# A change to a kernel

A Trainium2 kernel in Tile. Each change is traced through the code before it is run; then its result is given, and at the end why.

## The inputs

From the reference program:

~~~python
D_MODEL = 1024
BATCH = 1
SEQ = 256
DEPTH = 1
MEM_LEN = 256
EXPAND = 2
D_MIX = EXPAND * D_MODEL
GLA_HEADS = 4
GLA_HEAD_K = 128
GLA_HEAD_V = 256
GLA_KEY_WIDTH = GLA_HEADS * GLA_HEAD_K
GLA_VAL_WIDTH = GLA_HEADS * GLA_HEAD_V
GLA_LOWRANK = 16
GLA_GATE_TAU = 16.0
HGRN_HEADS = 4
HGRN_HEAD_DIM = 128
HGRN_WIDTH = HGRN_HEADS * HGRN_HEAD_DIM
LB_FLOOR = 1e-30
XATTN_HEADS = 4
XATTN_HEAD_DIM = 128
XATTN_WIDTH = XATTN_HEADS * XATTN_HEAD_DIM
SPLIT_SIZES = (GLA_KEY_WIDTH, GLA_KEY_WIDTH, GLA_VAL_WIDTH, GLA_LOWRANK,
               HGRN_WIDTH, HGRN_WIDTH, HGRN_WIDTH,
               XATTN_WIDTH,
               D_MIX)
D_IN_PROJ = 6160
CHUNK = 16
NORM_EPS = 1e-6
N_META = 16
D_FF = 2816
EPS = 1e-6
FOURIER_GROUPS = 8
FOURIER_GROUP_DIM = 64
D_FOURIER = FOURIER_GROUPS * FOURIER_GROUP_DIM
D_SCONV = 512
SCONV_WIDTH = 3
DN_HEADS = 4
DN_HEAD_DIM = 128
D_DN = DN_HEADS * DN_HEAD_DIM
DN_CONV_WIDTH = 3
CHUNK_2 = 64
N_BRANCH = 3
_drawn_inputs = setup_inputs
def setup_inputs(seed=0):
    out = dict(first_inputs(seed))
    for name, value in second_inputs(seed + 1).items():
        if name != "x":
            out[name + "_2"] = value
    return out
def setup_inputs(seed=0):
    import zlib
    import numpy as np
    out = dict(_drawn_inputs(seed))
    spreads = {}
    factors = {'dn_norm_2': 3.82}
    for name, (base, spread) in spreads.items():
        noise = np.random.default_rng([zlib.crc32(name.encode()), seed]).standard_normal(out[name].shape)
        drawn = base * np.exp(spread * noise) if base else spread * noise
        out[name] = __import__('jax').numpy.asarray(drawn.astype(out[name].dtype))
    for name, factor in factors.items():
        out[name] = (out[name] * factor).astype(out[name].dtype)
    return out
~~~

## The kernel

This version passes the check below. Parts that the changes do not touch are left out, as marked.

~~~python
from contextlib import ExitStack
import numpy as np
import concourse.bass as bass
import concourse.tile as tile
from concourse import mybir
from concourse._compat import with_exitstack
F32 = mybir.dt.float32
F32R = mybir.dt.float32r
I32 = mybir.dt.int32
AF = mybir.ActivationFunctionType
ALU = mybir.AluOpType
AX = mybir.AxisListType
MUL, ADD, SUB = ALU.mult, ALU.add, ALU.subtract
P = 128
T1 = 256
NMETA = 16
T2 = T1 + NMETA
KD = 8
KF = 22
TPC = 8
NTILES = 2256
NCH = NTILES // TPC
EPS = 1e-6
HSCALE = 128.0 ** -0.5
LB_FLOOR = 1e-30
PV = {}
_n = 0
# ... lines 28 to 34 left out
NPV = _n
CM_NAMES = ["eye", "ones"] + [f"f{i}" for i in range(1, 6)] + ["ui", "li", "su", "sl"] + [
    f"b{i}" for i in range(1, 6)] + ["d16"]
CM = {n: i for i, n in enumerate(CM_NAMES)}
class Buf:
    n = 0
    def __init__(self, shape, dtype, kind):
        self.shape, self.dtype, self.kind = tuple(shape), dtype, kind
        self.cols = int(np.prod(shape[1:]))
        self.at = None
        Buf.n += 1
        self.id = Buf.n
        self.first = self.last = self.opener = self.pe = None
        self.wl, self.rl = [], []
    def ap(self):
        if self.at is None:
            self.at = self.make()
        a = self.at
        if len(self.shape) > 2:
            names = "abcd"[:len(self.shape) - 1]
            kw = {c: d for c, d in zip(names, self.shape[1:])}
            a = a.rearrange(f"p ({' '.join(names)}) -> p {' '.join(names)}", **kw)
        return a if self.shape[0] == P else a[0:self.shape[0]]
class View:
    def __init__(self, buf, p0, ix, chain, dtype):
        self.buf, self.p0, self.np_, self.ix, self.chain, self.dtype = buf, p0[0], p0[1], ix, chain, dtype
        self._m = None
    @property
    def shape(self):
        return (self.np_,) + self.ix.shape
    def _new(self, ix, step, p=None, dtype=None):
        return View(self.buf, p or (self.p0, self.np_), ix, self.chain + (step,), dtype or self.dtype)
    def __getitem__(self, key):
        key = key if isinstance(key, tuple) else (key,)
        a, b, _ = key[0].indices(self.np_)
        return self._new(self.ix[key[1:]], ("get", key), (self.p0 + a, b - a))
    def rearrange(self, pat, **kw):
        def parse(t):
            out, cur = [], None
            for w in t.replace("(", " ( ").replace(")", " ) ").split():
                if w == "(":
                    cur = []
                elif w == ")":
                    out.append(cur)
                    cur = None
                elif cur is None:
                    out.append([w])
                else:
                    cur.append(w)
            return out[1:]
        lhs, rhs = (parse(t) for t in pat.split("->"))
        size = dict(kw)
        for grp, d in zip(lhs, self.ix.shape):
            known = int(np.prod([size[c] for c in grp if c in size]))
            for c in grp:
                if c not in size:
                    size[c] = d // known
        names = [c for g in lhs for c in g]
        x = self.ix.reshape([size[c] for c in names])
        x = x.transpose([names.index(c) for g in rhs for c in g])
        x = x.reshape([int(np.prod([size[c] for c in g])) for g in rhs])
        return self._new(x, ("rearrange", pat, kw))
    def unsqueeze(self, ax):
        return self._new(np.expand_dims(self.ix, ax - 1), ("unsqueeze", ax))
    def to_broadcast(self, shape):
        return self._new(np.broadcast_to(self.ix, shape[1:]), ("to_broadcast", list(shape)))
    def bitcast(self, dt):
        return self._new(self.ix, ("bitcast", dt), dtype=dt)
    @property
    def mask(self):
        if self._m is None:
            b = np.zeros(self.buf.cols, np.uint8)
            b[self.ix.ravel()] = 1
            self._m = int.from_bytes(np.packbits(b).tobytes(), "big")
        return self._m
    def ap(self):
        a = self.buf.ap()
        for st in self.chain:
            if st[0] == "get":
                a = a[st[1]]
            elif st[0] == "rearrange":
                a = a.rearrange(st[1], **st[2])
            else:
                a = getattr(a, st[0])(st[1])
        return a
class KTiles:
    def __init__(self, tiles):
        self.tiles = tiles
    def __getitem__(self, key):
        if isinstance(key[1], int):
            return self.tiles[key[1]][(key[0],) + tuple(key[2:])]
        return KTiles([t[(key[0],) + tuple(key[2:])] for t in self.tiles[key[1]]])
def real(x):
    return x.ap() if isinstance(x, View) else x
class Op:
    light = False
class Program:
    LAT = {"pe": 200, "act": 145, "dve": 130, "sp": 0}
    SWITCH = 1300
    WINDOW = 800
    def __init__(self, slots):
        self.slots = slots
        self.ops = []
        self.bufs = []
        self.opened = {}
        self.bias = 0
        self.lead = False
    def buf(self, shape, dtype, kind=None, name=""):
        b = Buf(shape, dtype, kind)
        b.name = name
        self.bufs.append(b)
        return View(b, (0, shape[0]), np.arange(b.cols).reshape(shape[1:]), (), dtype)
# ... lines 147 to 150 left out
        o.lead = self.lead
        o.opens, o.bufs = [], []
        preds = {b: 0 for b in behind}
        preds.update((b, 1) for b in after)
# ... lines 155 to 209 left out
        order, cur, dma, best = [], None, 0, dict.fromkeys(t)
# ... lines 211 to 296 left out
    CLASSES = (16, 64, 272, 544, 1088)
    def place(self, slack=400):
        def width(b):
            return min((c for c in self.CLASSES if c >= b.cols), default=b.cols)
        slots = []
        for b in sorted((b for b in self.bufs if b.kind is None and b.first is not None),
                        key=lambda b: (-width(b), b.first)):
            fit = None
# ... lines 305 to 309 left out
            if fit is None:
                slots.append((width(b), []))
                fit = (0, 0, len(slots) - 1)
            slots[fit[2]][1].append((b.first, b.last))
            b.slot = f"slot{fit[2]}"
        return sum(w for w, _ in slots)
WARM = 10
GAP = 8
GAP2 = 10
LEAD = 1000
MIX = (4, 5, 6, 7, 0)
MIXK = ("st",) * 4 + ("sd",) * 2
MIXR = ((1, 2), (3, 8), (9, 10), (11,))
AHEAD = {"sd": 2, "st": 1}
EV = 1000
NLEAD = 0
SL = True
R2 = False
RF = False
NDH, NCQ = 2, 2
GKK = ("st", "sd", "sd", "sd")
N0 = 3
NL = (0, 1, 1)
CONV_LEAD = 400
CAPS = {"wraw": 4, "wh": 5, "wl": 5, "st": 4, "sd": 4}
SET_LNEXP = "natural_log_exp_and_others"
SET_SILU = "silu_and_others"
TC_KW = {}
TSET = {AF.Exp: SET_LNEXP, AF.Ln: SET_LNEXP, AF.Silu: SET_SILU, AF.Tanh: SET_SILU}
def _n(ap):
    r = 1
    for d in ap.shape[1:]:
        r *= int(d)
    return r
@with_exitstack
def kernel_body(ctx: ExitStack, tc: tile.TileContext, xT, memT, metaT, ws, pvd, wupd, cmd, dftd,
                      out, order, dbg=None):
    nc = tc.nc
    V, S, TE = nc.vector, nc.scalar, nc.tensor
    sbp = ctx.enter_context(tc.tile_pool(name="sb", bufs=1))
    psp = ctx.enter_context(tc.tile_pool(name="ps", bufs=1, space=bass.MemoryType.PSUM))
    drp = ctx.enter_context(tc.tile_pool(name="dr", bufs=1, space=bass.MemoryType.DRAM))
    WT = {"wraw": F32, "wh": F32R, "wl": F32R}
    slots = {}
    for k, n in CAPS.items():
        slots[k] = [sbp.tile([P, TPC * P], WT[k], name=f"{k}{i}", tag=f"{k}{i}") if k in WT else
                    psp.tile([P, 512], F32, name=f"{k}{i}", tag=f"{k}{i}") for i in range(n)]
    pr = Program(slots)
    def sb(shape, name, dt=F32, kind=None):
        return pr.buf(shape, dt, kind, name)
    def sbk(K, T, name, dt=F32):
        pairs = [sb([P, 2, T], name, dt) for _ in range(K // 2)]
        r = KTiles([pairs[k // 2][:, k % 2] for k in range(K)])
        r.pairs = pairs
        return r
    def bank(kind="sd"):
        return pr.buf([P, 512], F32, kind)
    def is_ap(x):
        return not isinstance(x, (int, float))
    def in_ps(*aps):
        return any(is_ap(a) and a.buf.kind in ("st", "sd") for a in aps)
    def emit(eng, call, reads, writes, dur, tset=None, behind=(), after=(), **kw):
        def fn():
            call(**{k: real(v) for k, v in kw.items() if v is not None})
        return pr.op(eng, fn, reads, writes, dur, tset, behind, after)
    def act(out, in_, func, scale=1.0, bias=0.0, accum=None, behind=()):
        dur = (51 if in_ps(in_) else 93) + 0.8334 * _n(in_) + 93 * (is_ap(scale) + is_ap(bias))
        return emit("act", S.activation, [in_, scale, bias], [out, accum], dur, TSET.get(func), behind,
                    out=out, in_=in_, func=func, bias=bias, scale=scale, accum_out=accum)
    def cpy(out, in_):
        return emit("act", S.copy, [in_], [out], (51 if in_ps(in_) else 93) + 0.8334 * _n(in_), out=out, in_=in_)
    def tt(out, a, b, op, behind=()):
        return emit("dve", V.tensor_tensor, [a, b], [out], 69 + _n(out) / 0.96, None, behind, out=out, in0=a, in1=b, op=op)
    def stt(out, a, s, b, op0, op1):
        return emit("dve", V.scalar_tensor_tensor, [a, s, b], [out], 69 + _n(out) / 0.96 + 61 * is_ap(s),
                    out=out, in0=a, scalar=s, in1=b, op0=op0, op1=op1)
    def ts(out, a, s1, op0, s2=None, op1=None):
        def fn():
            kw = {} if op1 is None else {"op1": op1}
            V.tensor_scalar(out=real(out), in0=real(a), scalar1=real(s1), scalar2=real(s2), op0=op0, **kw)
        return pr.op("dve", fn, [a, s1, s2], [out], 69 + _n(out) / (0.96 if in_ps(a) else 1.92) + 61 * is_ap(s1))
    def vcpy(out, in_):
        return emit("dve", V.tensor_copy, [in_], [out], 69 + _n(out) / (0.96 if in_ps(in_) else 1.92),
                    out=out, in_=in_)
    def recip(out, in_):
        return emit("dve", V.reciprocal, [in_], [out], 69 + 6.3 * _n(out), out=out, in_=in_)
    def reduce(out, in_, op):
        return emit("dve", V.tensor_reduce, [in_], [out], 69 + _n(in_) / 0.96, out=out, in_=in_, axis=AX.X, op=op)
    def pick(out, mask, data):
        return emit("dve", V.copy_predicated, [mask, data, out], [out], 69 + _n(out) / 0.96,
                    out=out, mask=mask, data=data)
    def mset(out, v):
        return emit("dve", V.memset, [], [out], 69 + _n(out) / 0.96, ap=out, constant=v)
    def dma(out, in_, behind=(), after=(), rate=360.0):
        n = _n(out) * int(out.shape[0]) * 4
        return emit("sp", nc.sync.dma_start, [in_], [out], n / rate, None, behind, after, out=out, in_=in_)
    def mm(ps, lhsT, rhs, start=True, stop=True, behind=()):
        o = emit("pe", TE.matmul, [lhsT, rhs], [ps], 4 * max(_n(rhs) / 2.4, _n(lhsT) / 2.4, 25) + 3,
                 None, behind, out=ps, lhsT=lhsT, rhs=rhs, start=start, stop=stop)
        o.light = False
        return o
    def mm3(ps, groups, start, stop):
        def fn():
            o = real(ps)
            for i, (a, b) in enumerate(groups):
                TE.matmul(o, real(a), real(b), start=start and i == 0, stop=stop and i == len(groups) - 1)
        return pr.op("pe", fn, [x for g in groups for x in g], [ps], len(groups) * (_n(ps) / 2.4 + 2.6))
    def mms(prods):
        def fn():
            for ps, a, b in prods:
                TE.matmul(real(ps), real(a), real(b), start=True, stop=True)
        dur = sum(4 * max(_n(b) / 2.4, _n(a) / 2.4) + 4 for _, a, b in prods)
        o = pr.op("pe", fn, [x for _, a, b in prods for x in (a, b)], [p[0] for p in prods], dur)
        o.light = True
        return o
    def tpose(ps, in_, ident):
        return emit("pe", TE.transpose, [in_, ident], [ps], max(100, _n(ps)) + 8, out=ps, in_=in_, identity=ident)
    stream = {"raw": {}, "n": 0}
    def load(c):
        while stream["n"] <= c:
            raw = sb([P, TPC * P], "wraw", F32, "wraw")
            n = 2 if stream["n"] < NDH else 1
            for i in range(n):
                sl = slice(i * TPC * P // n, (i + 1) * TPC * P // n)
                dma(raw[:, sl], ws[stream["n"]][:, sl])
            stream["raw"][stream["n"]] = raw
            stream["n"] += 1
# ... lines 437 to 454 left out
    pv = sb([P, NPV], "pv")
# ... lines 456 to 458 left out
    def pc(name, i=0):
        o, w = PV[name]
        return pv[:, o + i:o + i + 1]
# ... lines 462 to 466 left out
    c_one, c_eps, c_lhs, c_eps2 = (cst[:, i:i + 1] for i in range(4))
    lnexps, silus = [], []
    def warm(n, behind=()):
        ps = bank()[:, 0:P]
        for i in range(n):
            mm(ps, wu, wu, behind=behind)
    warm(WARM)
    def silu(out, in_):
        silus.append(act(out, in_, AF.Silu, behind=lnexps))
    def preload(tset):
        pr.op("act", lambda: None, [], [], 0, tset, [silus[-1]])
    def split(H, L, src):
        cpy(H, src)
        tt(L, src, H.bitcast(F32), SUB)
    def split_scaled(H, L, src, col, behind=()):
        act(H, src, AF.Copy, scale=col, behind=behind)
        stt(L, src, col, H.bitcast(F32), MUL, SUB)
    def group(nms, K, xH, xL, T, kinds=(), t0s=None):
        pss = [bank(k) for k in kinds or ["st"] * len(nms)]
        t0s = t0s or [0] * len(nms)
        for k in range(K):
            for ps, (name, m), t in zip(pss, nms, t0s):
                wH, wL = take(name, k, m)
                h, l = xH[:, k, t:], xL[:, k, t:]
                mm3(ps[:, :T - t], [(wL, h), (wH, h), (wH, l)], k == 0, k == K - 1)
        return [ps[:, :T - t] for ps, t in zip(pss, t0s)]
    def groupA(name, ms, K, xH, xL, T):
        return group([(name, m) for m in ms], K, xH, xL, T)
    def groupB(name, nb, K, xH, xL, ntt=2):
        pss = [bank("st") for _ in range(ntt)]
        for k in range(K):
            wH, wL = take(name, k, nb * 4, 4)
            for t, ps in enumerate(pss):
                a, b = xH[:, k, t * P:(t + 1) * P], xL[:, k, t * P:(t + 1) * P]
                mm3(ps, [(a, wL), (a, wH), (b, wH)], k == 0, k == K - 1)
        return pss
    class SumSq:
        def __init__(self, T, name, nlate=2):
            self.T, self.name, self.acc, self.n, self.late = T, name, None, 0, []
            self.first_late = KD - nlate
        def add(self, src, scale=1.0, lead=False):
            q = sb([P, self.T], self.name + "_q")
            self.n += 1
            if self.n > self.first_late:
                pr.bias, pr.lead = -LEAD, lead
            act(q, src, AF.Square, scale=scale)
            pr.bias, pr.lead = 0, False
            if self.n > self.first_late:
                self.late.append(q)
            elif self.acc is None:
                self.acc = q
            else:
                tt(self.acc, self.acc, q, ADD)
        def total(self):
            ps = bank()[:, :self.T]
            mm(ps, cmv("ones"), self.acc, True, not self.late)
            pr.bias = -LEAD
            for q in self.late:
                self.end = mm(ps, cmv("ones"), q, False, q is self.late[-1])
            pr.bias = 0
            return ps
    def rsqrt_le(out, ps, D, lbias=0.0, eps=None, lead=False):
        was, pr.bias, pr.lead = pr.bias, -LEAD if lead else 0, lead
        act(out, ps, AF.Ln, scale=1.0 / D, bias=c_eps if eps is None else eps)
        o = act(out, out, AF.Exp, scale=-0.5, bias=lbias)
        pr.bias, pr.lead = was, False
        return o
    def log_sigmoid(out, x, tmp):
        act(tmp, x, AF.Abs)
        act(tmp, tmp, AF.Exp, scale=-1.0)
        act(tmp, tmp, AF.Ln, bias=c_one)
        stt(out, x, 0.0, tmp, ALU.min, SUB)
    def sigmoid(out, x, tmp):
        log_sigmoid(out, x, tmp)
        act(out, out, AF.Exp)
    xH, xL = sbk(KD, T1, "xH", F32R), sbk(KD, T1, "xL", F32R)
    for k in range(0, KD, 2):
        dma(xr.pairs[k // 2], xT[:, k:k + 2])
        load(k // 2)
    for k in range(KD):
        split_scaled(xH[:, k], xL[:, k], xr[:, k], pc("norm", k))
    cm = sb([P, len(CM_NAMES), P], "cm")
    def cmv(n):
        return cm[:, CM[n]]
    wup = sb([16, 512], "wup")
    def token_stats(src, name, behind=()):
        acc2 = None
        for pair in src.pairs:
# ... lines 555 to 558 left out
            else:
                tt(acc2, acc2, sq, ADD)
        acc = sb([P, T1], name + "_acc")
        tt(acc, acc2[:, 0], acc2[:, 1], ADD)
        ps = bank()
        mm(ps[:, :T1], cmv("ones"), acc)
        r = sb([P, T1], name + "_r")
        rsqrt_le(r, ps[:, :T1], 1024)
        ps2 = bank()
        for t in range(2):
            mm(ps2[:, t:t + 1], acc[:, t * P:(t + 1) * P], cmv("ones")[:, 0:1])
        rc = sb([P, 2], name + "_rc")
        rsqrt_le(rc, ps2[:, 0:2], 1024)
# ... lines 572 to 581 left out
    for h, ps in enumerate(pss):
        tt(gk[:, h], ps, r1, MUL)
    (ps,) = groupA("glr", [0], KD, xH, xL, T1)
# ... lines 585 to 591 left out
        ps = bank()[:, :T1]
# ... lines 593 to 595 left out
    act(ga, ga, AF.Exp, scale=-1.0)
    act(ga, ga, AF.Ln, bias=c_one)
    tt(ga, gt, ga, ADD)
    act(ga, ga, AF.Exp, scale=-1.0 / 16.0)
    for h, ps in enumerate(groupA("gq", range(4), KD, xH, xL, T1)):
# ... lines 601 to 607 left out
        def half(x, b, n):
            return x.rearrange("p u (n two b) -> p u n two b", two=2, b=b)[:, :, :, n]
        def queries(x, b):
            return x.rearrange("p t h (n two b) -> p (t h) n two b", two=2, b=b)[:, :, :, 1]
# ... lines 612 to 627 left out
            def part(x, n):
                return x.rearrange("p u (n two) -> p u n two", two=2)[:, :, :, n:n + 1]
# ... lines 630 to 670 left out
    on = [None] * 16
# ... lines 672 to 674 left out
    def head_norm(pss, pt, cols, D, idx, both=None):
# ... lines 676 to 680 left out
        H, L = sb([P, T1], "hn_H", F32R), sb([P, T1], "hn_L", F32R)
# ... lines 682 to 686 left out
        for i, ps in enumerate(pss):
            o = sb([P, T1], "on")
# ... lines 689 to 703 left out
    def rounds(gens, width):
        live, gens = [], list(gens)
        while live or gens:
            if gens and len(live) < width:
                live.append(gens.pop(0))
            live = [g for g in live if next(g, live) is None]
# ... lines 710 to 732 left out
    for h, ps in enumerate(groupA("hf", range(4), KD, xH, xL, T1)):
# ... lines 734 to 737 left out
    act(hk, hk, AF.Exp, scale=-1.0)
# ... lines 739 to 741 left out
    for h, ps in enumerate(groupA("hq", range(4), KD, xH, xL, T1)):
# ... lines 743 to 748 left out
    hold = [pr.ops[-1]]
# ... lines 750 to 753 left out
    def parts3(a, b):
        return [(a[1], b[0]), (a[0], b[0]), (a[0], b[1])]
    def pair(shape, name):
        return sb(shape, name + "H", F32R), sb(shape, name + "L", F32R)
    mkp, mvp, xqp = pair([P, 4, T1], "mk"), pair([P, 2, 512], "mv"), pair([P, 4, T1], "xq")
    xq = sb([P, 4, T1], "xq")
    for h, ps in enumerate(groupA("xq", range(4), KD, xH, xL, T1)):
# ... lines 761 to 764 left out
        for t, ps in enumerate(groupB("gv", nb, KD, xH, xL)):
# ... lines 766 to 768 left out
    for h, ps in enumerate(groupA("mk", range(4), KD, mH, mL, T1)):
        tt(mk[:, h], ps, rm, MUL)
        split(mkp[0][:, h], mkp[1][:, h], mk[:, h])
    for t, ps in enumerate(groupB("mv", 0, KD, mH, mL)):
# ... lines 773 to 775 left out
        ps = bank().rearrange("p (t m) -> p t m", t=2)
# ... lines 777 to 803 left out
    for t, ps in enumerate(groupB("hi", 0, KD, xH, xL)):
# ... lines 805 to 809 left out
    act(fw2, fw2, AF.Ln, bias=c_eps)
    norm_ins.append(act(fw2, fw2, AF.Exp, scale=0.5))
    wg0 = sb([P, 8], "wg0")
    g_o = PV["gains"][0]
# ... lines 814 to 817 left out
    h0 = sbk(KD, T2, "h0")
# ... lines 819 to 826 left out
    ps = bank()[:, :NMETA]
# ... lines 828 to 840 left out
        for i, ps in enumerate(groupA("gate", [m0, m0 + 1], KD, xH, xL, T1)):
# ... lines 842 to 853 left out
    for m in range(KD):
        (ps,) = groupA("w_out", [m], 16, mxH, mxL, T1)
# ... lines 856 to 858 left out
        sq_b.add(x1[:, m])
    rsqrt_le(rn[:, NMETA:], sq_a.total(), 1024, eps=c_eps2, lead=True)
    rf = sb([P, T1], "rf")
    lnexps[:] = [rsqrt_le(rf, sq_b.total(), 1024, lead=RF)]
    for k in range(KD):
        stt(h0[:, k, NMETA:T2], x1[:, k], pc("final", k), rf, MUL, MUL)
    def ffn(wi, wo, aH, aL, T, r, hid_cb):
        fH, fL = sbk(KF, T, "fH", F32R), sbk(KF, T, "fL", F32R)
        n0 = N0 if T == T1 else 2
        pairs = [tuple(range(n0))] + [(i,) for i in range(n0, KF)]
        for pr in pairs:
            ms = [(wi, i + (KF if s else 0)) for i in pr for s in range(2)]
            pss = group(ms, KD, aH, aL, T, ("st",) * 4 + ("sd",) * (len(ms) - 4) if len(ms) > 4 else ())
            for j, i in enumerate(pr):
                pa, pb = pss[2 * j], pss[2 * j + 1]
# ... lines 874 to 878 left out
                tt(a, a, b, MUL)
                split(fH[:, i], fL[:, i], a)
        preload(SET_LNEXP)
        for m in range(KD):
            (ps,) = groupA(wo, [m], KF, fH, fL, T)
            hid_cb(m, ps)
    y1 = sbk(KD, T2, "y1")
    sq1 = SumSq(T2, "sq1")
    def ffn1_out(m, ps):
        sq1.add(ps, lead=SL)
        act(y1[:, m], ps, AF.Copy, scale=hg[:, m:m + 1])
    ffn("ffn1_wi", "ffn1_wo", hH, hL, T2, rn, ffn1_out)
    ry = sb([P, T2], "ry")
    rsqrt_le(ry, sq1.total(), 1024, lead=True)
    warm(GAP, [sq1.end])
    h1 = sbk(KD, T2, "h1")
    nH, nL = sbk(KD, T2, "nH", F32R), sbk(KD, T2, "nL", F32R)
    sq2 = SumSq(T2, "sq2", NL[1])
    for k in range(KD):
        pr.bias, pr.lead = -LEAD if k < 4 else 0, k < NLEAD
        tt(y1[:, k], y1[:, k], ry, MUL)
        tt(h1[:, k], y1[:, k], h0[:, k], ADD)
        split_scaled(nH[:, k], nL[:, k], h1[:, k], pv[:, g_o + 16 + k:g_o + 17 + k])
        pr.bias, pr.lead = 0, False
        sq2.add(h1[:, k])
    r2 = sb([P, T2], "r2")
    rsqrt_le(r2, sq2.total(), 1024, lead=R2)
    dma(cm[:, 7:17], cmd[:, 7:17], hold)
    bd = sb([P, 256], "bd")
    tm = sb([P, 3, 256], "tm")
    dma(bd, dftd[:, 0:256], hold)
    dma(tm, dftd[:, 256:1024].rearrange("p (c t) -> p c t", c=3), hold)
    TQ = NMETA - 2
    CH = [(0, 16), (16, 128), (144, 128)]
    qkv_ps = {}
    first = MIX
    qt0 = [TQ if m < 4 else 0 for m in range(12)]
    ps, *pss = group([("dn_logit", 0)] + [("qkv", m) for m in first], KD, nH, nL, T2, MIXK,
                     [0] + [qt0[m] for m in first])
    qkv_ps.update(zip(first, pss))
    lg = sb([16, T2], "lg")
    pr.bias = -EV
    tt(lg, ps[0:16], r2[0:16], MUL)
    pr.bias = 0
    lt = sb([P, 3, 16], "lt")
    mset(lt, 0.0)
    ps = bank()
    for c, (t0, n) in enumerate(CH):
        tpose(ps[0:n, c * 16:(c + 1) * 16], lg[:, t0:t0 + n], cmv("eye")[0:16, 0:16])
        vcpy(lt[0:n, c], ps[0:n, c * 16:(c + 1) * 16])
    beta = sb([P, 3, 8], "beta")
# ... lines 930 to 932 left out
    gx = sb([P, 3, 8], "gx")
    tt(gx, lt[:, :, 8:16], pv[:, do:do + 8].unsqueeze(1).to_broadcast([P, 3, 8]), ADD)
    act(gdec, gx, AF.Abs)
    act(gdec, gdec, AF.Exp, scale=-1.0)
    act(gdec, gdec, AF.Ln, bias=c_one)
    stt(gdec, gx, 0.0, gdec, ALU.max, ADD)
    tt(gdec, gdec, ea.unsqueeze(1).to_broadcast([P, 3, 8]), MUL)
    ts(gdec, gdec, -1.0, MUL)
    gdH, gdL = sb([P, 3, 8], "gdH", F32R), sb([P, 3, 8], "gdL", F32R)
    split(gdH, gdL, gdec)
    cmr = sb([P, 2, P], "cmr", F32R)
    cpy(cmr, cm[:, CM["su"]:CM["sl"] + 1])
    CMR = {"su": 0, "sl": 1}
    def pad_tile(name, t0=0):
        u = sb([P, T2 + 2], name)
        if t0 == 0:
            mset(u[:, 0:1], 0.0)
        mset(u[:, T2 + 1:T2 + 2], 0.0)
        return u
# ... lines 952 to 954 left out
    def conv3(dst, u, wcol, t0=0):
        act(dst, u[:, t0 + 1:T2 + 1], AF.Copy, scale=wcol(1))
        stt(dst, u[:, t0:T2], wcol(0), dst, MUL, ADD)
        stt(dst, u[:, t0 + 2:T2 + 2], wcol(2), dst, MUL, ADD)
    for ms in (first,) + MIXR:
        if ms[0] not in qkv_ps:
            qkv_ps.update(zip(ms, group([("qkv", m) for m in ms], KD, nH, nL, T2, (), [qt0[m] for m in ms])))
        for m in ms:
# ... lines 963 to 967 left out
            pr.bias = 0
            t0 = NMETA if t0 else 0
            c = sb([P, T2], "cv")[:, t0:]
            conv3(c, u, lambda j: pc("dnconv", j * 12 + m), t0)
            if part == 2:
                act(dst[:, h], c, AF.Silu)
            else:
# ... lines 975 to 977 left out
                pt = bank()[:, t0:T2]
                mm(pt, cmv("ones"), q)
                rsqrt_le(q, pt, 1.0, lbias=c_lhs if part == 0 else 0.0)
                tt(dst[:, h, t0:], c, q, MUL)
    ktok = [sb([P, 4, P], "ktok") for _ in range(3)]
    vtok = [sb([P, 4, P], "vtok") for _ in range(3)]
    for src, dst in ((kT, ktok), (vt, vtok)):
        for c, (t0, n) in enumerate(CH):
            ps = bank()
            for h in range(4):
                tpose(ps[0:n, h * P:(h + 1) * P], src[:, h, t0:t0 + n], cmv("eye"))
            cpy(dst[c][0:n].rearrange("p h d -> p (h d)"), ps[0:n])
    def ecols(c0, c1):
        n, m = CH[c0][1], c1 - c0
        e = sb([P, 5, m, 8], f"ecol{c0}")
        ps = bank()[:, 0:40 * m].rearrange("p (a c b) -> p a c b", c=m, b=8)
        for i, nm in enumerate(("ui", "li", "sl", "su")):
            mm(ps[0:n, i], cmv(nm)[0:n, 0:n], gdec[0:n, c0:c1])
        mm(ps[:, 4], cmv("ones")[0:n], gdec[0:n, c0:c1])
        act(e[0:n, 0:4], ps[0:n, 0:4], AF.Exp)
        act(e[:, 4], ps[:, 4], AF.Exp)
        return [e[:, :, c] for c in range(m)]
    ec = ecols(0, 1) + ecols(1, 3)
    def decay_maps(d, c, want_e):
        n = CH[c][1]
        tri, strict = (("ui", "sl"), ("li", "su"))[d]
        Gs = []
        for g in (gdH, gdL):
            G = sb([P, 4, P], "Gd", F32R)[0:n, :, 0:n]
            tt(G, cmv(tri)[0:n, 0:n].unsqueeze(1).to_broadcast([n, 4, n]),
               g[0:n, c, d * 4:d * 4 + 4].bitcast(F32).unsqueeze(2).to_broadcast([n, 4, n]), MUL)
            Gs.append(G)
        dm = sb([P, 4, P], "Dm")[0:n, :, 0:n]
        ps = bank()
        pv_ = ps[0:n, 0:4 * n].rearrange("p (h i) -> p h i", h=4)
        mm3(pv_, [(cmr[0:n, CMR[strict], 0:n], G) for G in Gs], True, True)
        act(dm, pv_, AF.Exp)
        tt(dm, dm, cmv(tri)[0:n, 0:n].unsqueeze(1).to_broadcast([n, 4, n]), MUL)
        qd = None
        if want_e:
            ps = bank()
            mm3(ps, [(ones_r[0:n], G.rearrange("p h i -> p (h i)")) for G in Gs], True, True)
            ee = sb([P, 4, P], "Ee")
            act(ee, ps.rearrange("p (h i) -> p h i", h=4), AF.Exp)
            qd = sb([P, 4, P], "qd")
            t0 = CH[c][0]
            tt(qd, qT[:, :, t0:t0 + n], ee, MUL)
        return dm, qd
    def systems(c, dirs):
        t0, n = CH[c]
        N, AT = {}, {}
# ... lines 1029 to 1035 left out
        QD = {}
# ... lines 1037 to 1046 left out
    def level(N, W, X, n, d, lev, last=False):
        b = 1 << (lev - 1)
        ps = bank()[0:n, 0:4 * n].rearrange("p (h i) -> p h i", h=4)
        for h in range(4):
            mm(ps[:, h], N[:, h], X[:, h])
        Y = sb([P, 4, P], "Yi")[0:n, :, 0:n]
        act(Y, ps, AF.Copy, scale=-1.0)
        yield
        ps = bank()[0:n, 0:4 * n].rearrange("p (h i) -> p h i", h=4)
        for h in range(4):
            mm(ps[:, h], Y[:, h], W[:, h])
        def half(x, i):
            return x.rearrange("p h (n two b) -> p h n two b", two=2, b=b)[:, :, :, i]
# ... lines 1060 to 1064 left out
        ps = bank()[0:n, 0:4 * n].rearrange("p (h i) -> p h i", h=4)
# ... lines 1066 to 1069 left out
    def parts(N, W, X, d, b, last):
# ... lines 1071 to 1073 left out
        def cut(t, r, c, h):
            return t[r[0]:r[1], h, c[0]:c[1]]
        def mat():
            return bank().rearrange("p (h i) -> p h i", h=4)
        ps = mat()
        mms([(cut(ps, y, x, h), cut(N, x, y, h), cut(X, x, x, h)) for x, y in fs for h in range(4)])
        Y = sb([P, 4, P], "Yi")
# ... lines 1081 to 1084 left out
        ps = mat()
# ... lines 1086 to 1094 left out
    def inverse_small(key, N, n, d, nlev):
        W = sb([P, 4, P], "Wi")[0:n, :, 0:n]
        X = sb([P, 4, P], "Xi")[0:n, :, 0:n]
# ... lines 1098 to 1100 left out
        ps = bank()[0:n, 0:4 * n].rearrange("p (h i) -> p h i", h=4)
# ... lines 1102 to 1108 left out
    B = 16
    big = [(0, 1), (0, 2), (1, 1), (1, 2)]
    HS = 8 * (B * P + B)
    nd = [drp.tile([1, 4 * HS], F32, name=f"nd{i}", tag=f"nd{i}") for i in range(4)]
    xd = [drp.tile([P, B * B], F32, name=f"xd{i}", tag=f"xd{i}") for i in range(2)]
# ... lines 1114 to 1118 left out
    for c in range(3):
        N, AT, QD = systems(c, (0,) if c == 0 else (0, 1))
# ... lines 1121 to 1138 left out
    for j in range(B - 1):
        n, m = B - 1 - j, j + 1
        pd = sb([P, 64], "pd")[:, 0:n * m].rearrange("p (r c) -> p r c", c=m)
        tt(pd, Lt[:, m:, j:j + 1].to_broadcast([P, n, m]), Rt[:, j:j + 1, 0:m].to_broadcast([P, n, m]), MUL)
        tt(Rt[:, m:, 0:m], Rt[:, m:, 0:m], pd, SUB)
    vcpy(Tt, Rt.rearrange("p r c -> p c r"))
    comp = []
    for i, (a, b) in enumerate(((Tt, Rt), (Rt, Tt))):
        ws_ = [dma(xd[i][sl], x[sl].rearrange("p r c -> p (r c)")) for sl, x in ((slice(0, 64), a), (slice(64, P), b))]
        t = sb([P, 16, B], "comp")
        dma(t, xd[i].rearrange("s x -> (s x)").rearrange("(g p i) -> p g i", g=16, i=B), after=ws_, rate=60.0)
        comp.append(t)
    uf = sb([P, 4, T2], "uf")
    HT = T2 // 2
    uo = sb([P, 4, HT], "uo")
    um = sb([P, 4, 2, P], "um")
    ur = sb([P, 4, P], "ur")[0:32 + HT - P - 1]
    for f0 in range(0, 4, 2):
        for i, ps in enumerate(groupA("u_f", [f0, f0 + 1], KD, nH, nL, T2)):
            tt(uf[:, f0 + i], ps, r2, MUL)
        lo, hi_ = uf[:, f0:f0 + 2, 1:HT], uf[:, f0:f0 + 2, HT + 1:T2][:, :, ::-1]
        tt(uo[:, f0:f0 + 2, 0:HT - 1], lo, hi_, SUB)
        tt(lo, lo, hi_, ADD)
        ps = bank().rearrange("p (f a x) -> p f a x", f=2, a=2)
        for i in range(2):
            mm(ps[:, i, 0], uf[:, f0 + i, 0:P], bd[:, 0:P])
            mm(ps[:, i, 1], uo[:, f0 + i, 0:P], bd[:, P:256])
        cpy(um[:, f0:f0 + 2], ps)
    ps = bank().rearrange("p (f x) -> p f x", f=4)
    for f in range(4):
        mm(ps[0:32, f], uf[:, f, P:P + 32], bd[:, 0:P])
        mm(ps[32:32 + HT - P - 1, f], uo[:, f, P:HT - 1], bd[:, P:256])
    cpy(ur, ps[0:32 + HT - P - 1])
    yH, yL = sb([P, 4, T1], "yH", F32R), sb([P, 4, T1], "yL", F32R)
    for f in range(4):
        ps = bank()[:, :T1]
        mm(ps, um[:, f, 0], tm[:, 0], True, False)
        mm(ps, um[:, f, 1], tm[:, 1], False, False)
        mm(ps, ur[:, f], tm[0:32 + HT - P - 1, 2], False, True)
        cpy(yH[:, f], ps)
        tt(yL[:, f], ps, yH[:, f].bitcast(F32), SUB)
    def inverse(key):
        d, c = key
        i = big.index(key)
        WX = []
        for t in comp:
            x = sb([P, 4, P], "Wi")
            tt(x.rearrange("p h (b i) -> p h b i", i=B),
               t[:, 4 * i:4 * i + 4].unsqueeze(2).to_broadcast([P, 4, 8, B]),
               cmv("d16").rearrange("p (b i) -> p b i", i=B).unsqueeze(1).to_broadcast([P, 4, 8, B]), MUL)
            WX.append(x)
        W, X = WX
        inv[key] = W
        yield from level(Ns[key], W, X, P, d, 5)
        yield from parts(Ns[key], W, X, d, 32, False)
        yield from parts(Ns[key], W, X, d, 64, True)
    work += [inverse(k) for k in big]
    while work:
        work = [w for w in work if next(w, work) is None]
    for kk_, v in dn_in.items():
        dn_in[kk_] = (inv[kk_],) + v
    def dn_chunk(d, c, Sin, want_state):
        t0, n = CH[c]
        W, AT, QD = dn_in[d, c]
        if Sin is None:
            R = vtok[c][0:n]
        else:
# ... lines 1206 to 1208 left out
            R = sb([P, 4, P], "Rr")
            neg = sb([P, 4], "neg")
            ts(neg, ec[c][:, d, d * 4:d * 4 + 4], -1.0, MUL)
            for h in range(4):
                stt(R[:, h], ps[:, h * P:(h + 1) * P], neg[:, h:h + 1], vtok[c][:, h], MUL, ADD)
        ps = bank()
        for h in range(4):
            mm(ps[0:n, h * P:(h + 1) * P], W[:, h], R[:, h])
        vn = sb([P, 4, P], "vn")[0:n]
        tt(vn, ps[0:n].rearrange("p (h v) -> p h v", h=4),
           beta[0:n, c, d * 4:d * 4 + 4].unsqueeze(2).to_broadcast([n, 4, P]), MUL)
        So = None
        if want_state:
            kd = sb([P, 4, P], "kd")[0:n]
            tt(kd, ktok[c][0:n], ec[c][0:n, 2 + d, d * 4:d * 4 + 4].unsqueeze(2).to_broadcast([n, 4, P]), MUL)
            ps = bank()
            for h in range(4):
# ... lines 1226 to 1247 left out
        for i, ps in enumerate(groupA("z", [h0_, h0_ + 1], KD, nH[:, :, NMETA:], nL[:, :, NMETA:], T1)):
# ... lines 1249 to 1252 left out
    def dn_head(h):
        b = bank()
        for c in (1, 2):
            n = len(terms[c])
            for i, (x, y) in enumerate(terms[c]):
                mm(b[:, (c - 1) * P:c * P], x[:, h], y[:, h], i == 0, i == n - 1)
        yield
        yield from head_norm([b[:, :T1]], b[:, T1:], [pc("dn_norm")], 128, h)
        tt(on[h], on[h], zs[:, h], MUL)
        split(dH[:, h], dL[:, h], on[h])
# ... lines 1263 to 1266 left out
    for j in range(4):
# ... lines 1268 to 1277 left out
        tt(bt, bt, c, MUL)
        split(cH[:, j], cL[:, j], bt)
    mg = sbk(KD, T1, "mg")
    gH, gL = sbk(KD, T1, "gH", F32R), sbk(KD, T1, "gL", F32R)
    def gate2(b, m):
        (pg,) = groupA("gate2", [b * 8 + m], KD, nH[:, :, NMETA:], nL[:, :, NMETA:], T1)
        e = sb([P, T1], "g2")
        g = sb([P, T1], "g2x")
        tt(g, pg, r2[:, NMETA:], MUL)
        silus.append(act(e, g, AF.Tanh, scale=0.5))
        return e
    for b, (wn, bH, bL) in enumerate((("w_fourier", yH, yL), ("w_sconv_out", cH, cL), ("w_dn_out", dH, dL))):
        if b == 2:
            ahead = [gate2(b, m) for m in range(KD)]
        for m in range(KD):
            e = ahead[m] if b == 2 else gate2(b, m)
            (py,) = groupA(wn, [m], 4, bH, bL, T1)
            if b == 0:
                stt(mg[:, m], e, 1.0, py, ADD, MUL)
            else:
                stt(e, e, 1.0, py, ADD, MUL)
                tt(mg[:, m], mg[:, m], e, ADD)
            if b == 2:
                act(gH[:, m], mg[:, m], AF.Copy, scale=0.5)
                stt(gL[:, m], mg[:, m], 0.5, gH[:, m].bitcast(F32), MUL, SUB)
    preload(SET_LNEXP)
    y2 = sbk(KD, T1, "y2")
    sq3 = SumSq(T1, "sq3")
    for ms in ((0, 1, 2, 3), (4, 5), (6,), (7,)):
        for m, ps in zip(ms, groupA("w_out_2", ms, KD, gH, gL, T1)):
            sq3.add(ps, lead=SL)
            act(y2[:, m], ps, AF.Copy, scale=pv[:, g_o + 24 + m:g_o + 25 + m])
    r3 = sb([P, T1], "r3")
    rsqrt_le(r3, sq3.total(), 1024, lead=True)
    warm(GAP2, [sq3.end])
    h2 = sbk(KD, T1, "h2")
    qH, qL = sbk(KD, T1, "qH", F32R), sbk(KD, T1, "qL", F32R)
    sq4 = SumSq(T1, "sq4", NL[2])
    for k in range(KD):
        pr.bias, pr.lead = -LEAD if k < 4 else 0, k < NLEAD
        tt(y2[:, k], y2[:, k], r3, MUL)
        tt(h2[:, k], y2[:, k], h1[:, k, NMETA:], ADD)
        split_scaled(qH[:, k], qL[:, k], h2[:, k], pv[:, g_o + 32 + k:g_o + 33 + k])
        pr.bias, pr.lead = 0, False
        sq4.add(h2[:, k])
    r4 = sb([P, T1], "r4")
    lnexps[:] = [rsqrt_le(r4, sq4.total(), 1024, lead=R2)]
    y3 = sbk(KD, T1, "y3")
    sq5 = SumSq(T1, "sq5")
    def ffn2_out(m, ps):
        sq5.add(ps, lead=SL)
        act(y3[:, m], ps, AF.Copy, scale=hg[:, 8 + m:9 + m])
    ffn("ffn2_wi", "ffn2_wo", qH, qL, T1, r4, ffn2_out)
    r5 = sb([P, T1], "r5")
    rsqrt_le(r5, sq5.total(), 1024, lead=True)
    pss = [bank("sd" if k < 3 else "st")[:, :T1] for k in range(4)]
    for k, ps in enumerate(pss):
        mm(ps, cmv("eye"), h2[:, k], True, False)
    for k, ps in enumerate(pss):
        tt(y3[:, k], y3[:, k], r5, MUL)
        mm(ps, cmv("eye"), y3[:, k], False, True)
        cpy(y3[:, k], ps)
        if k < 2:
            dma(out[:, k], y3[:, k])
    dma(out[:, 2:4], y3.pairs[1])
    pr.lead = True
    for i in range(2, 4):
        y = y3.pairs[i]
        tt(y, y, r5.unsqueeze(1).to_broadcast([P, 2, T1]), MUL)
        for sl in (slice(0, 2),) if i == 2 else (slice(0, 1), slice(1, 2)):
            tt(y[:, sl], y[:, sl], h2.pairs[i][:, sl], ADD)
            dma(out[:, 2 * i + sl.start:2 * i + sl.stop], y[:, sl])
    pr.lead = False
    assert len(order) == NTILES, len(order)
    seq = pr.schedule()
    pr.place()
    for b in pr.bufs:
        if b.kind is None:
            b.make = lambda b=b: sbp.tile([P, b.cols], b.dtype, name=b.slot, tag=b.slot)
# ... lines 1357 to 1364 left out
def _consts():
    j, i = np.meshgrid(np.arange(P), np.arange(P), indexing="ij")
    m = {"eye": j == i, "ones": j >= 0, "ui": j <= i, "li": j >= i, "su": j < i, "sl": j > i}
    m["d16"] = (j // 16) == (i // 16)
    for lev in range(1, 6):
        b = 1 << (lev - 1)
        same = (j // (2 * b)) == (i // (2 * b))
        f = same & ((j // b) % 2 == 0) & ((i // b) % 2 == 1)
        m[f"f{lev}"] = f
        m[f"b{lev}"] = f.T
    return np.ascontiguousarray(np.stack([m[n] for n in CM_NAMES], 1).astype(np.float32))
def _dft():
    f = np.arange(64)
    a = 2 * np.pi * (np.outer(f, f) % 64) / 64
    sc = 1.0 / np.sqrt(T2 * 64.0)
    z = np.zeros((64, 64))
    c, s = np.cos(a) * sc, np.sin(a) * sc
    bd = np.concatenate([np.block([[c, z], [z, c]]), np.block([[s, z], [z, s]])], 1)
    t, o = np.arange(T2), np.arange(NMETA, T2)
    b = 2 * np.pi * (np.outer(t, o) % T2) / T2
    co, si, h = np.cos(b), -np.sin(b), T2 // 2
    q = np.zeros((3, P, T1))
    q[0], q[1] = co[0:P], si[1:P + 1]
    q[2, 0:h + 1 - P] = co[P:h + 1]
    q[2, 32:32 + h - P - 1] = si[P + 1:h]
    return np.ascontiguousarray(np.concatenate([bd, *q], 1).astype(np.float32))
def _fm(a):
    t, f = a.shape
    return np.ascontiguousarray(a.T.reshape(f // P, P, t).transpose(1, 0, 2))
def _cols(v):
    return np.asarray(v).reshape(-1, P).T
def host_inputs(inputs, order):
    g = {k: np.asarray(v) for k, v in inputs.items()}
    def padc(a):
        return np.concatenate([a, np.zeros((a.shape[0], P - a.shape[1]), a.dtype)], 1)
    w1, w2, kv = g["w_in"][0], g["w_in_2"][0], g["w_mem_kv"][0]
    mats = {
        "gq": w1[:, 0:512], "gk": w1[:, 512:1024], "gv": w1[:, 1024:2048], "glr": padc(w1[:, 2048:2064]),
        "hq": w1[:, 2064:2576], "hf": w1[:, 2576:3088], "hi": w1[:, 3088:3600], "xq": w1[:, 3600:4112],
        "gate": w1[:, 4112:6160], "mk": kv[:, 0:512], "mv": kv[:, 512:1024], "w_out": g["w_out"][0],
# ... lines 1405 to 1416 left out
        "gains": _cols(g["norm_gains_2"]), "gla_b": _cols(g["gla_b_gate"]), "gla_norm": _cols(g["gla_norm_w"]),
        "hgrn_lb": _cols(g["hgrn_lower_bounds"]), "hgrn_norm": _cols(g["hgrn_norm_w"]),
        "xattn_norm": _cols(g["xattn_norm_w"]), "sconv": _cols(g["sconv_w_2"]), "dnconv": _cols(g["dn_conv_w_2"]),
        "dn_norm": _cols(g["dn_norm_2"]),
        "a_log": np.broadcast_to(g["dn_A_log_2"].reshape(1, 8), (P, 8)),
        "dt_bias": np.broadcast_to(g["dn_dt_bias_2"].reshape(1, 8), (P, 8)),
    }
    pv = np.ascontiguousarray(np.concatenate([vecs[n] for n in PV], 1))
    return {
        "xT": _fm(g["x"][0]), "memT": _fm(g["mem"][0]), "metaT": _fm(g["meta_tokens_2"]),
        "ws": ws.reshape(NCH, P, TPC * P), "pv": pv,
        "wup": np.ascontiguousarray(g["gla_w_gate_up"][0]), "cm": _consts(), "dft": _dft(),
    }
_SHAPES = {
    "xT": (P, KD, T1), "memT": (P, KD, T1), "metaT": (P, KD, NMETA), "ws": (NCH, P, TPC * P),
    "pv": (P, NPV), "wup": (16, 512), "cm": (P, len(CM_NAMES), P), "dft": (P, 4 * 256),
}
def kernel(**inputs):
    import concourse.bacc as _bacc
    import concourse.tile as _tile
    from concourse.bass_utils import run_bass_kernel_spmd as _run
    nc = _bacc.Bacc("TRN2", target_bir_lowering=False, num_devices=1)
    args = [nc.dram_tensor(f"in_{n}_dram", s, F32, kind="ExternalInput").ap() for n, s in _SHAPES.items()]
    args.append(nc.dram_tensor("out_0_dram", (P, KD, T1), F32, kind="ExternalOutput").ap())
    order = []
    with _tile.TileContext(nc) as tc:
        kernel_body(tc, *args, order)
    arrays = {f"in_{n}_dram": a for n, a in host_inputs(inputs, order).items()}
    r = _run(nc, [arrays], core_ids=[0])
    o = r.results[0]["out_0_dram"]
    return np.ascontiguousarray(o.transpose(2, 1, 0).reshape(1, T1, KD * P))
~~~

## The check

Each version is built for the chip and then run in the instruction-level simulator with its race detector on. The run must end, and the outputs must be finite and agree with the reference within bounds. A version can fail by a data race, a semaphore race, a deadlock, NaN or inf, wrong values, a read of memory that it has not written, or a refusal by the build. The simulator fills memory that was never written with NaN and refuses most reads of bytes that still belong to an earlier tile. Tile gives a tile its slot at its first write; tiles of one tag take their slots in the order in which the code first writes them, while other ready work may be reordered; a deadlock over slots is found when the kernel is built.

## Change 1, to the kernel above

~~~diff
--- before.py
+++ after.py
@@ -327,6 +327,10 @@
 R2 = False
 RF = False
 NDH, NCQ = 2, 2
+GA = False
+XA = False
+CUT = 0
+LCUT = 1
 GKK = ("st", "sd", "sd", "sd")
 N0 = 3
 NL = (0, 1, 1)
@@ -525,10 +529,15 @@
                 self.end = mm(ps, cmv("ones"), q, False, q is self.late[-1])
             pr.bias = 0
             return ps
+    def cuts(T, n):
+        return [slice(i * T // n, (i + 1) * T // n) for i in range(n)]
     def rsqrt_le(out, ps, D, lbias=0.0, eps=None, lead=False):
         was, pr.bias, pr.lead = pr.bias, -LEAD if lead else 0, lead
-        act(out, ps, AF.Ln, scale=1.0 / D, bias=c_eps if eps is None else eps)
-        o = act(out, out, AF.Exp, scale=-0.5, bias=lbias)
+        sls = cuts(_n(out), LCUT if lead else 1)
+        for sl in sls:
+            act(out[:, sl], ps[:, sl], AF.Ln, scale=1.0 / D, bias=c_eps if eps is None else eps)
+        for sl in sls:
+            o = act(out[:, sl], out[:, sl], AF.Exp, scale=-0.5, bias=lbias)
         pr.bias, pr.lead = was, False
         return o
     def log_sigmoid(out, x, tmp):
@@ -896,18 +905,19 @@
     sq2 = SumSq(T2, "sq2", NL[1])
     for k in range(KD):
         pr.bias, pr.lead = -LEAD if k < 4 else 0, k < NLEAD
-        tt(y1[:, k], y1[:, k], ry, MUL)
-        tt(h1[:, k], y1[:, k], h0[:, k], ADD)
-        split_scaled(nH[:, k], nL[:, k], h1[:, k], pv[:, g_o + 16 + k:g_o + 17 + k])
+        for c in cuts(T2, 2 if k < CUT else 1):
+            tt(y1[:, k, c], y1[:, k, c], ry[:, c], MUL)
+            tt(h1[:, k, c], y1[:, k, c], h0[:, k, c], ADD)
+            split_scaled(nH[:, k, c], nL[:, k, c], h1[:, k, c], pv[:, g_o + 16 + k:g_o + 17 + k])
         pr.bias, pr.lead = 0, False
         sq2.add(h1[:, k])
     r2 = sb([P, T2], "r2")
     rsqrt_le(r2, sq2.total(), 1024, lead=R2)
     dma(cm[:, 7:17], cmd[:, 7:17], hold)
     bd = sb([P, 256], "bd")
-    tm = sb([P, 3, 256], "tm")
+    tm = sb([P, 3, T2 // 2], "tm")
     dma(bd, dftd[:, 0:256], hold)
-    dma(tm, dftd[:, 256:1024].rearrange("p (c t) -> p c t", c=3), hold)
+    dma(tm, dftd[:, 256:256 + 3 * (T2 // 2)].rearrange("p (c t) -> p c t", c=3), hold)
     TQ = NMETA - 2
     CH = [(0, 16), (16, 128), (144, 128)]
     qkv_ps = {}
@@ -1004,8 +1014,12 @@
         Gs = []
         for g in (gdH, gdL):
             G = sb([P, 4, P], "Gd", F32R)[0:n, :, 0:n]
-            tt(G, cmv(tri)[0:n, 0:n].unsqueeze(1).to_broadcast([n, 4, n]),
-               g[0:n, c, d * 4:d * 4 + 4].bitcast(F32).unsqueeze(2).to_broadcast([n, 4, n]), MUL)
+            if g is gdL and GA and c > 0:
+                for h in range(4):
+                    act(G[:, h], cmv(tri)[0:n, 0:n], AF.Copy, scale=g[0:n, c, d * 4 + h:d * 4 + h + 1].bitcast(F32))
+            else:
+                tt(G, cmv(tri)[0:n, 0:n].unsqueeze(1).to_broadcast([n, 4, n]),
+                   g[0:n, c, d * 4:d * 4 + 4].bitcast(F32).unsqueeze(2).to_broadcast([n, 4, n]), MUL)
             Gs.append(G)
         dm = sb([P, 4, P], "Dm")[0:n, :, 0:n]
         ps = bank()
@@ -1170,22 +1184,32 @@
         mm(ps[32:32 + HT - P - 1, f], uo[:, f, P:HT - 1], bd[:, P:256])
     cpy(ur, ps[0:32 + HT - P - 1])
     yH, yL = sb([P, 4, T1], "yH", F32R), sb([P, 4, T1], "yL", F32R)
+    yf = sb([P, 4, T1], "yf")
+    nl = HT + 1 - NMETA
     for f in range(4):
-        ps = bank()[:, :T1]
-        mm(ps, um[:, f, 0], tm[:, 0], True, False)
-        mm(ps, um[:, f, 1], tm[:, 1], False, False)
-        mm(ps, ur[:, f], tm[0:32 + HT - P - 1, 2], False, True)
-        cpy(yH[:, f], ps)
-        tt(yL[:, f], ps, yH[:, f].bitcast(F32), SUB)
+        ps = bank()[:, 0:2 * HT].rearrange("p (a o) -> p a o", a=2)
+        mm(ps[:, 0], um[:, f, 0], tm[:, 0], True, False)
+        mm(ps[:, 0], ur[0:HT + 1 - P, f], tm[0:HT + 1 - P, 2], False, True)
+        mm(ps[:, 1], um[:, f, 1], tm[:, 1], True, False)
+        mm(ps[:, 1], ur[32:32 + HT - P - 1, f], tm[32:32 + HT - P - 1, 2], False, True)
+        sn = sb([P, HT], "sn")
+        cpy(sn, ps[:, 1])
+        tt(yf[:, f, 0:nl], ps[:, 0, NMETA - 1:], sn[:, NMETA - 1:], ADD)
+        tt(yf[:, f, nl:], ps[:, 0, 0:HT - 1][:, ::-1], sn[:, 0:HT - 1][:, ::-1], SUB)
+        split(yH[:, f], yL[:, f], yf[:, f])
     def inverse(key):
         d, c = key
         i = big.index(key)
         WX = []
         for t in comp:
             x = sb([P, 4, P], "Wi")
-            tt(x.rearrange("p h (b i) -> p h b i", i=B),
-               t[:, 4 * i:4 * i + 4].unsqueeze(2).to_broadcast([P, 4, 8, B]),
-               cmv("d16").rearrange("p (b i) -> p b i", i=B).unsqueeze(1).to_broadcast([P, 4, 8, B]), MUL)
+            if XA and t is comp[1]:
+                for j in range(8):
+                    act(x[:, :, j * B:(j + 1) * B], t[:, 4 * i:4 * i + 4], AF.Copy, scale=cmv("d16")[:, j * B:j * B + 1])
+            else:
+                tt(x.rearrange("p h (b i) -> p h b i", i=B),
+                   t[:, 4 * i:4 * i + 4].unsqueeze(2).to_broadcast([P, 4, 8, B]),
+                   cmv("d16").rearrange("p (b i) -> p b i", i=B).unsqueeze(1).to_broadcast([P, 4, 8, B]), MUL)
             WX.append(x)
         W, X = WX
         inv[key] = W
@@ -1315,9 +1339,10 @@
     sq4 = SumSq(T1, "sq4", NL[2])
     for k in range(KD):
         pr.bias, pr.lead = -LEAD if k < 4 else 0, k < NLEAD
-        tt(y2[:, k], y2[:, k], r3, MUL)
-        tt(h2[:, k], y2[:, k], h1[:, k, NMETA:], ADD)
-        split_scaled(qH[:, k], qL[:, k], h2[:, k], pv[:, g_o + 32 + k:g_o + 33 + k])
+        for c in cuts(T1, 2 if k < CUT else 1):
+            tt(y2[:, k, c], y2[:, k, c], r3[:, c], MUL)
+            tt(h2[:, k, c], y2[:, k, c], h1[:, k, NMETA + c.start:NMETA + c.stop], ADD)
+            split_scaled(qH[:, k, c], qL[:, k, c], h2[:, k, c], pv[:, g_o + 32 + k:g_o + 33 + k])
         pr.bias, pr.lead = 0, False
         sq4.add(h2[:, k])
     r4 = sb([P, T1], "r4")
@@ -1380,10 +1405,10 @@
     z = np.zeros((64, 64))
     c, s = np.cos(a) * sc, np.sin(a) * sc
     bd = np.concatenate([np.block([[c, z], [z, c]]), np.block([[s, z], [z, s]])], 1)
-    t, o = np.arange(T2), np.arange(NMETA, T2)
-    b = 2 * np.pi * (np.outer(t, o) % T2) / T2
-    co, si, h = np.cos(b), -np.sin(b), T2 // 2
-    q = np.zeros((3, P, T1))
+    h = T2 // 2
+    b = 2 * np.pi * (np.outer(np.arange(T2), np.arange(1, h + 1)) % T2) / T2
+    co, si = np.cos(b), -np.sin(b)
+    q = np.zeros((3, P, h))
     q[0], q[1] = co[0:P], si[1:P + 1]
     q[2, 0:h + 1 - P] = co[P:h + 1]
     q[2, 32:32 + h - P - 1] = si[P + 1:h]
@@ -1429,7 +1454,7 @@
     }
 _SHAPES = {
     "xT": (P, KD, T1), "memT": (P, KD, T1), "metaT": (P, KD, NMETA), "ws": (NCH, P, TPC * P),
-    "pv": (P, NPV), "wup": (16, 512), "cm": (P, len(CM_NAMES), P), "dft": (P, 4 * 256),
+    "pv": (P, NPV), "wup": (16, 512), "cm": (P, len(CM_NAMES), P), "dft": (P, 256 + 3 * (T2 // 2)),
 }
 def kernel(**inputs):
     import concourse.bacc as _bacc
~~~

### Trace

1. The hunks, in order.
- Constants `GA = False`, `XA = False`, `CUT = 0`, `LCUT = 1`.
- `cuts` is added; `rsqrt_le` loops over column slices of `out` and `ps`.
- The `y1`/`h1`/`nH`/`nL` loop is wrapped in `cuts(T2, ...)`.
- `tm` shrinks from [P, 3, 256] to [P, 3, 136]; its DMA reads `dftd[:, 256:664]`.
- `decay_maps` gets a `GA` branch.
- Fourier output loop: new SBUF buffers `yf` [P, 4, 256] and `sn` [P, 136]; one "sd" bank per `f`, viewed [P, 2, 136]; four matmuls; one copy, two `tt`, one `split`.
- `inverse` gets an `XA` branch.
- The `y2`/`h2`/`qH`/`qL` loop is wrapped in `cuts(T1, ...)`.
- `_dft` builds columns 1..136 instead of 16..271.
- `_SHAPES["dft"]` becomes (P, 664).

2. Do the switches alter anything? `LCUT = 1` gives `cuts(n, 1) = [slice(0, n)]`. The printed `out` and `ps` arguments of `rsqrt_le` are two-dimensional ([P, 256], [P, 2], [P, 272], `rn[:, NMETA:]`, `q`), so `out[:, sl]` is the whole operand and `o` is still the single Exp. The calls inside `head_norm` and lines 828 to 840 are left out and are not judged. `k < CUT` is false for every k, so `c` is `slice(0, 272)` or `slice(0, 256)`; `h1[:, k, NMETA + 0:NMETA + 256]` is 16:272, the former `NMETA:`. `KTiles.__getitem__` with an integer `key[1]` forwards `(key[0],) + key[2:]`, so the third index works. `GA` and `XA` are false and the old `tt` lines run. The loop variable `c` is rebound by `for c, (t0, n) in enumerate(CH)` before its next use; after the second loop no printed line reads `c`. These hunks emit the same instructions as before.

3. Do host and device agree on `dft`? `bd` is 256 columns, `q` is (3, 128, 136), so the concatenation has 256 + 408 = 664 columns, equal to `256 + 3 * (T2 // 2)`. `co` and `si` are [272, 136]. `q[0] = co[0:128]`, `q[1] = si[1:129]`, `q[2, 0:9] = co[128:137]`, `q[2, 32:39] = si[129:136]`: 9 and 7 rows, matching the targets. The DMA slice 256:664 split with `c=3` gives [P, 3, 136] and fills all of `tm`. Column j holds output token o = j + 1.

4. Shapes of the four matmuls, with HT = 136.
- `um[:, f, 0]` [128, 128] against `tm[:, 0]` [128, 136]; rows are tokens 0..127 of the folded `uf`.
- `ur[0:9, f]` against `tm[0:9, 2]`; `ur` rows 0..31 come from `uf[:, f, P:P + 32]`, so rows 0..8 are tokens 128..136, paired with `co[128:137]`.
- `um[:, f, 1]` against `tm[:, 1]`; `uo` column j is token j + 1, paired with `si[1:129]`.
- `ur[32:39, f]` against `tm[32:39, 2]`; `uo[:, f, P:HT - 1]` is columns 128..134, tokens 129..135, paired with `si[129:136]`.
The old third matmul covered rows 0..38 with rows 9..31 of `tm[:, 2]` zero, so dropping them loses nothing. `cpy(ur, ps[0:39])` writes every row now read. Both operands of the fourth matmul start at partition 32, and the Trainium skill, TensorE: Matmul & The Clock Gate, names 0/32/64/96 as the start partitions that a tile position must match. The output is 136 fp32 columns in one bank.

5. Does the second `start=True` spoil the first group? Columns 0..135 and 136..271 share one bank. The Trainium skill, PSUM — Partial Sum Buffer, states that a first matmul clears the written-bits of the whole bank on its quadrants but not the data, and that matmuls complete in program order. In written order: matmul 1 clears and writes A; matmul 2 adds onto A; matmul 3 clears the bits and writes B; matmul 4 adds onto B. A is finished before the second clear and is only read afterwards. If matmul 3 were moved between 1 and 2, matmul 2 would overwrite A. The ordering is made in `op` and `schedule`, which are left out; `Buf` has `opener` and `pe` fields whose use is not printed. On the printed lines the groups do not overlap.

6. Row tiles in one bank. The same page warns that TensorE writes from different row tiles into one bank collide when concurrent. Matmul 2 uses rows 0..8 and matmul 4 rows 32..38, both into this bank. Between them stands matmul 3 with K = 128, which occupies all array rows, and matmul 4 writes exactly the bytes matmul 3 writes. The two small matmuls are not neighbours. For f + 1 the next matmul goes to a new `bank()`. Whether a full-array matmul followed by a 32-row tile counts as a collision, the Trainium skill does not say; this remains a risk, not a finding.

7. Two engines reading the bank. `cpy(sn, ps[:, 1])` reads on ScalarE. Both `tt` lines read `ps[:, 0]` on VectorE and also read `sn`, so each waits on the copy through the data dependency. The copy waits on matmul 4, the last writer. Each `tt` has one PSUM input and one SBUF input, which is allowed. The banks are Tile PSUM tiles, and Tile serialises two engines on one bank, which covers reuse of the four "sd" slots.

8. Values. For output token o, y[o] = C[o] + S[o], with C from `co` and S from `si`. Cosine is even and sine odd under o → 272 − o, so y[272 − o] = C[o] − S[o]. `nl = 136 + 1 − 16 = 121`.
- First `tt`: `ps[:, 0, 15:]` has 121 columns. `yf` column 0 is token 16, j = 15, o = 16. Column 120 is token 136, j = 135, o = 136.
- Second `tt`: `yf[:, f, 121:]` has 135 columns; `0:135` reversed starts at j = 134. Column 121 is token 137 = 272 − 135, j = 134. Column 188 is token 204 = 272 − 68, j = 134 − 67 = 67, o = 68. Column 255 is token 271 = 272 − 1, j = 0.
The sign is `SUB` with C first. All 256 columns of `yf[:, f]` are written before `split` reads them, for f = 0 through 3, and `sn` is written whole. `split` yields the same high/low pair as the removed lines, from SBUF instead of PSUM.

9. Is the reversed PSUM read legal? `ps[:, 0, 0:135][:, ::-1]` is an fp32 VectorE read with step −1, starting at element 134, element-aligned, and ending at element 0 of the bank. The partition still comes from dim 0. The SBUF twin `sn[:, 0:135][:, ::-1]` stays inside `sn`. The step is an element step within the row; a measured statement on backward PSUM reads is something the Trainium skill does not say, so a refusal is possible but not shown.

10. Space. `tm` falls from 768 columns (class 1088) to 408 (class 544). `yf` at 1024 columns takes class 1088, and `sn` at 136 takes class 272. The worst growth is a few KiB per partition, partly offset. The fit in `place` is left out, so the total cannot be formed. PSUM use stays one "sd" bank per f.

11. Weighing. No certain fault was found: shapes, coverage and the symmetry arithmetic agree. Possible faults, by order of meeting: a build refusal over space or the reversed PSUM operand; a bank conflict for the partition-32 matmul; the two groups interleaved. The riskiest new access is `mm(ps[:, 1], um[:, f, 1], tm[:, 1], True, False)`, and it is closed by `mm(ps[:, 0], ur[0:HT + 1 - P, f], ..., False, True)` ending the first group ahead of it. The version is expected to pass.

Verdict before the run: it passes the check (chance of passing: 72 in 100).

### Result

The version failed with a data race.

~~~text
PsumBankConflict: PSUM bank conflict (core 0): PE WRITE(sd2_83) and the earlier PE WRITE(sd2_83) both use PSUM bank 6, partitions 0-31, and nothing orders them: the earlier instruction is PE instruction #4086 and engine PE is only synchronized with PE instructions through #4079. PSUM collision: two Tensor Engine matmuls from different row tiles (stationary operands at SBUF partitions 0 and 32, tiling mode 32x128) write the same PSUM bank quadrant (partitions 0-127 and 0-127) without ordering. The PE array runs different row tiles of one tiling mode concurrently; on trn2 this is NRT error 1004 (PSUM_COLLISION) at 4 or more fp32 columns per matmul and silently wrong sums at 1-2 columns.
Prior Instruction I-6510 :  PE Matmult wait:S[Activation_49]>=725 out=[dt.float32@sd2_83_set:[[512, 128], [1, 136]]] in=[dt.float32@slot2_1195_set+272:[[408, 9], [1, 136]], dt.float32@slot25_6499_set:[[512, 9], [1, 128]]] start_tensor_calc=False stop_tensor_calc=True tile_size=(32, 128) tile_position=(0, 0) 
Current Instruction I-6514 :  PE Matmult out=[dt.float32@sd2_83_set+136:[[512, 128], [1, 136]]] in=[dt.float32@slot2_1195_set+13328:[[408, 7], [1, 136]], dt.float32@slot25_6499_set+16384:[[512, 7], [1, 128]]] start_tensor_calc=False stop_tensor_calc=True tile_size=(32, 128) tile_position=(32, 0)  update:S[PE_49]+=9
~~~

## Trying a fix

Step 6 met this pair but let matmul 3 shield it. I-6510 is matmul 2: 9 rows, `tile_position=(0, 0)`, output at 0. I-6514 is matmul 4: 7 rows, `tile_position=(32, 0)`, output at `+136`; its offset 13328 = 32 × 408 + 272 is `tm[32:39, 2]`. Both write sd2_83, bank 6, with no wait between; PE is synchronized only through #4079, short of #4086. To the detector, the full-array matmul 3 between them is queue order only, which does not separate row tiles. The two lines reading `ur[0:...]` and `ur[32:...]` set it off. Both remainders need one row tile: 39 rows from partition 0, with zero rows hiding the other kind, hence a fourth `tm` block. Separate banks would also do, but take a second "sd" slot.

~~~diff
--- before.py
+++ after.py
@@ -916,7 +916,7 @@
     dma(cm[:, 7:17], cmd[:, 7:17], hold)
     bd = sb([P, 256], "bd")
-    tm = sb([P, 3, T2 // 2], "tm")
+    tm = sb([P, 4, T2 // 2], "tm")
     dma(bd, dftd[:, 0:256], hold)
-    dma(tm, dftd[:, 256:256 + 3 * (T2 // 2)].rearrange("p (c t) -> p c t", c=3), hold)
+    dma(tm, dftd[:, 256:256 + 4 * (T2 // 2)].rearrange("p (c t) -> p c t", c=4), hold)
     TQ = NMETA - 2
     CH = [(0, 16), (16, 128), (144, 128)]
@@ -1190,7 +1190,7 @@
         ps = bank()[:, 0:2 * HT].rearrange("p (a o) -> p a o", a=2)
         mm(ps[:, 0], um[:, f, 0], tm[:, 0], True, False)
-        mm(ps[:, 0], ur[0:HT + 1 - P, f], tm[0:HT + 1 - P, 2], False, True)
+        mm(ps[:, 0], ur[:, f], tm[0:32 + HT - P - 1, 2], False, True)
         mm(ps[:, 1], um[:, f, 1], tm[:, 1], True, False)
-        mm(ps[:, 1], ur[32:32 + HT - P - 1, f], tm[32:32 + HT - P - 1, 2], False, True)
+        mm(ps[:, 1], ur[:, f], tm[0:32 + HT - P - 1, 3], False, True)
         sn = sb([P, HT], "sn")
         cpy(sn, ps[:, 1])
@@ -1409,8 +1409,8 @@
     b = 2 * np.pi * (np.outer(np.arange(T2), np.arange(1, h + 1)) % T2) / T2
     co, si = np.cos(b), -np.sin(b)
-    q = np.zeros((3, P, h))
+    q = np.zeros((4, P, h))
     q[0], q[1] = co[0:P], si[1:P + 1]
     q[2, 0:h + 1 - P] = co[P:h + 1]
-    q[2, 32:32 + h - P - 1] = si[P + 1:h]
+    q[3, 32:32 + h - P - 1] = si[P + 1:h]
     return np.ascontiguousarray(np.concatenate([bd, *q], 1).astype(np.float32))
 def _fm(a):
@@ -1455,5 +1455,5 @@
 _SHAPES = {
     "xT": (P, KD, T1), "memT": (P, KD, T1), "metaT": (P, KD, NMETA), "ws": (NCH, P, TPC * P),
-    "pv": (P, NPV), "wup": (16, 512), "cm": (P, len(CM_NAMES), P), "dft": (P, 256 + 3 * (T2 // 2)),
+    "pv": (P, NPV), "wup": (16, 512), "cm": (P, len(CM_NAMES), P), "dft": (P, 256 + 4 * (T2 // 2)),
 }
 def kernel(**inputs):
~~~

Both remainder matmuls now start at partition 0 with 39 rows, so they share one row tile, as the old third matmul did. All 39 rows of `ur` are written, and zero rows of `tm` cancel the unwanted ones. `tm` grows to 4 × 136 = 544 columns, still class 544; `dft` has 800 on both sides. Remaining risks: an interleaving of the two groups by the left-out scheduler, or a value fault that the conflict hid. A pass is likely. Chance of passing: 86 in 100.

The patched version passed the check.

The run confirms that one row tile for both remainder matmuls removes the conflict; a chip was not tried. The patch cures the fault without adding a wait. It gives up the shortened contractions: each again reads 39 rows, and `tm` and `dft` gain 136 columns. "Both remainders need one row tile" is too strong, as the cause's own separate banks show. That matmul 3 runs between them rests on the left-out scheduler.

## Why change 1 failed

The Trainium skill, PSUM — Partial Sum Buffer, gives the rule: different row tiles may not access one bank at the same time, and software has to synchronise them. Disjoint columns do not help. Before the change, one remainder matmul, started at partition 0, kept a second row tile out. On a chip, overlap would give error 1004 at 136 columns; whether the two overlap there was not run.

The trace in hindsight. Step 6 found the pair and cited the rule, then let it go: "The two small matmuls are not neighbours." It treated a full-array matmul in between as protection, where the page it cites asks for synchronisation by software. Its closing doubt was about that matmul and a 32-row tile, not about the two 32-row tiles that the message names, and step 11 then wrongly found no certain fault. The printed slices `ur[0:HT + 1 - P, f]` and `ur[32:32 + HT - P - 1, f]`, one `bank()` for both, and no order beyond the queue between two TensorE writes under Tile were enough to forecast the conflict.

Step 11 listed a bank conflict but named the second `start=True` as the riskiest new access. That start, the reversed PSUM read, `yf` and `sn` all remain in the patched version. The counts in steps 3, 4 and 8 hold for the failing version.

To carry over. When short-contraction matmuls take operands that start at different 32-partition offsets, check whether they write the same PSUM bank. Different columns or another matmul in between do not count as protection; a wait, separate banks or a common row tile does.
